# Modulated transformer block with indexed attention and gated feed-forward network

A Trainium2 kernel in Tile, and a series of changes to it. Each change is traced through the code, then its result is given.

The kernel walks a list `plan` of weight tiles. Each step loads a weight tile by DMA, splits it into a high and a low F32R part, and issues three matmuls per product into PSUM banks, with four slots under tag `mm` and four under tag `aux`. Side work such as rope, normalisation, index scores and merging lives in Python generators, which `run` resumes between steps according to the estimated clocks `now["pe"]` and `now["ve"]`. The framework gives each tile a slot at its first write and adds the semaphores that tracked dependencies need, two TensorE instructions getting queue order only, while the code fixes the order in which tiles of one tag are first written. The last part is the down projection, whose final `LAST` steps of the g = 1 pass are held back and issued block by block, so that each row block `t` can be normalised and stored while the next is multiplied.

## The inputs

The reference program's inputs, by name, type and shape:

~~~text
x: float32 [1, 512, 2048]
c: float32 [1, 2048]
w_mod: float32 [1, 2048, 12288]
b_mod: float32 [1, 12288]
g_pre_mix: float32 [1, 2048]
g_post_mix: float32 [1, 2048]
w_in: float32 [1, 2048, 8784]
gmlp_ln_g: float32 [1, 1024]
gmlp_ln_b: float32 [1, 1024]
gmlp_w_s: float32 [1, 8, 128, 128]
gmlp_b_s: float32 [1, 8, 128]
q_lat_norm_g: float32 [1, 512]
w_q_up: float32 [1, 512, 1024]
w_qidx_up: float32 [1, 512, 1024]
kidx_ln_g: float32 [1, 64]
kidx_ln_b: float32 [1, 64]
w_proj_a: float32 [1, 1024, 2048]
w_proj_b: float32 [1, 1024, 2048]
w_out: float32 [1, 2048, 2048]
g_pre_ffn: float32 [1, 2048]
g_post_ffn: float32 [1, 2048]
w_ffn_gate: float32 [1, 2048, 5632]
w_ffn_up: float32 [1, 2048, 5632]
w_ffn_down: float32 [1, 5632, 2048]
~~~

## The kernel

This version passes the check below. Parts that the changes do not touch are left out, as marked.

~~~python
from contextlib import ExitStack
import numpy as np
import concourse.bass as bass
import concourse.tile as tile
from concourse import mybir
from concourse.masks import make_identity
F32 = mybir.dt.float32
F32R = mybir.dt.float32r
I32 = mybir.dt.int32
AF = mybir.ActivationFunctionType
ALU = mybir.AluOpType
AX = mybir.AxisListType
P = 128
S = 512
D = 2048
KD = D // P
FF = 5632
KF = FF // P
H = 8
HI = 16
HT = 256
EPS = 1e-6
FILL = -3.3e38
MARK = -3.4028e38
NEG = -1e30
DMA_AHEAD = 4
SPLIT_AHEAD = 2
FILL_UNITS = 5
KA = 5
PREP_RATE = 0.6
MODS_M = 20
LAST = 4
EV_SLACK = 0.0
PE_SLACK = 0.3
V_GPM, V_GOM, V_GPF, V_GOF, V_QG, V_LG, V_LB, N_VEC = 0, 16, 32, 48, 64, 68, 76, 84
class Side:
    def __init__(self, name, gen):
        self.name, self.gen, self.hold, self.ready, self.done = name, gen, 0, 0.0, False
        self.kind, self.arg = "ev", 0.0
        self.advance()
    def advance(self):
        try:
            self.kind, self.arg = next(self.gen)
        except StopIteration:
            self.done = True
class Step:
    def __init__(self, src, mm, n=1024, dur=5.2, post=None, pre=None, cost=0.0):
        self.src, self.mm, self.n, self.dur, self.post, self.pre, self.cost = src, mm, n, dur, post, pre, cost
def build(tc, a, out):
    nc = tc.nc
    with ExitStack() as ctx:
        ctx.enter_context(tc.manual_schedule())
        body(ctx, tc, nc, a, out)
def body(ctx, tc, nc, a, out):
    PSUM = bass.MemoryType.PSUM
    sy, gq = nc.sync, nc.gpsimd
    def tt(o, x, y, op):
        nc.vector.tensor_tensor(out=o, in0=x, in1=y, op=op)
    def ts(o, x, s1, op0, s2=None, op1=None):
        kw = {} if op1 is None else {"op1": op1}
        nc.vector.tensor_scalar(out=o, in0=x, scalar1=s1, scalar2=s2, op0=op0, **kw)
    def stt(o, x, s, y, op0, op1, **kw):
        nc.vector.scalar_tensor_tensor(out=o, in0=x, scalar=s, in1=y, op0=op0, op1=op1, **kw)
    def act(o, x, f, **kw):
        nc.scalar.activation(o, x, f, **kw)
    def f32(t):
        return t.bitcast(F32)
    def split(src, h, l):
        nc.scalar.copy(h, src)
        tt(l, src, f32(h), ALU.subtract)
    def pool(name, side="left", **kw):
        return tc.alloc_tile_pool(name=name, bufs=1, side=side, **kw)
    const = ctx.enter_context(tc.tile_pool(name="const", bufs=1))
    wp = ctx.enter_context(tc.tile_pool(name="wp", bufs=1))
    pp = ctx.enter_context(tc.tile_pool(name="pp", bufs=1, space=PSUM))
    drp = ctx.enter_context(tc.tile_pool(name="drp", bufs=1, space=bass.MemoryType.DRAM))
    def ps_mm(name="ps"):
        return pp.tile([P, 512], F32, name=name, tag="mm", bufs=4)
    def ps_aux(name="pa"):
        return pp.tile([P, 512], F32, name=name, tag="aux", bufs=4)
    def banks(name):
        return [ps_mm(name) if i < 4 else ps_aux(name) for i in range(8)]
# ... lines 83 to 86 left out
    def start(name, gen):
        side.append(Side(name, gen))
        side[-1].ready = max(now["ve"], now["pe"]) + 1.0
        side.sort(key=lambda s: s.name in ("mods", "index"))
    def drain(*names):
        for s in list(side):
            while s.name in names and not s.done:
                if s.kind == "ev":
# ... lines 95 to 106 left out
    def fetch(i):
        raw = wp.tile([P, 1024], F32, name="wraw", tag="wraw", bufs=3)
        sy.dma_start(raw[:, :plan[i].n], plan[i].src)
        loaded[i] = raw
    def load(i):
        pump()
        if not stream and i < len(plan) and i not in loaded:
            fetch(i)
    stream, used = [], {"row": 0}
    def pump():
        while stream:
# ... lines 118 to 122 left out
            else:
                if len(mods.raw) >= used["row"] + 3:
                    return
                mods.load(i)
            stream.pop(0)
    def divide(i):
        if i < len(plan) and i not in parts:
            while i not in loaded:
                load(i)
            st, raw = plan[i], loaded[i]
            p, n = (wp, 3) if i < len(plan) - LAST + 3 else (E["p"], LAST - 3)
            h = p.tile([P, 1024], F32R, name="wh", tag="wh", bufs=n)
            l = p.tile([P, 1024], F32R, name="wl", tag="wl", bufs=n)
            split(raw[:, :st.n], h[:, :st.n], l[:, :st.n])
            parts[i] = (h, l)
    def ahead():
        return DMA_AHEAD if prepared["n"] == KD else DMA_AHEAD - 1
    def run():
        post, pcost = None, 0.0
        for i, st in enumerate(plan):
# ... lines 143 to 153 left out
            now["pe"] += st.dur
            for s in list(side):
                while not s.done and s.kind != "pe" and now["ve"] < now["pe"] - EV_SLACK:
                    now["ve"] += s.arg
# ... lines 158 to 163 left out
            free = 4 - sum(s.hold for s in side)
            for s in list(side):
                least, most = s.arg if s.kind == "pe" and isinstance(s.arg, tuple) else (s.arg, s.arg)
                if not s.done and s.kind == "pe" and least <= free and s.ready <= now["pe"] - PE_SLACK:
# ... lines 168 to 176 left out
    def mm3(ps, wh, wl, xh, xl, first, last):
        nc.tensor.matmul(ps, wl, xh, start=first, stop=False)
        nc.tensor.matmul(ps, wh, xh, start=False, stop=False)
        nc.tensor.matmul(ps, wh, xl, start=False, stop=last)
    def nat3(ps, xh, xl, wh, wl, first, last):
        nc.tensor.matmul(ps, xl, wh, start=first, stop=False)
        nc.tensor.matmul(ps, xh, wh, start=False, stop=False)
        nc.tensor.matmul(ps, xh, wl, start=False, stop=last)
    ident = const.tile([P, P], F32, name="ident")
    make_identity(nc, ident)
    ones = const.tile([P, P], F32, name="ones")
    nc.vector.memset(ones, 1.0)
    eps = const.tile([P, 1], F32, name="eps")
    nc.vector.memset(eps, EPS)
    vec = const.tile([P, N_VEC], F32, name="vec")
    bmod = const.tile([P, 96], F32, name="bmod")
    macc = const.tile([P, 2, 96], F32, name="macc")
    mod = const.tile([P, 96], F32, name="mod")
    gsm = const.tile([P, KD], F32, name="gsm")
    gsf = const.tile([P, KD], F32, name="gsf")
    gg = const.tile([P, 32], F32, name="gg")
    q_d = drp.tile([H, P, S], F32, name="q_d")
    k_d = drp.tile([H, P, S], F32, name="k_d")
    kn_d = drp.tile([8, P, 512], F32, name="kn_d")
    v_d = drp.tile([H, P, 4, P], F32, name="v_d")
    qi_d = drp.tile([3, 4, P, 512], F32R, name="qi_d")
    x1_d = drp.tile([4, P, D], F32, name="x1_d")
    gg_d = drp.tile([32, P], F32, name="gg_d")
    xpool = pool("xpool")
    Xh = xpool.tile([P, 2, KD, HT], F32R, name="Xh")
    Xl = xpool.tile([P, 2, KD, HT], F32R, name="Xl")
    def two(t):
        return t.rearrange("p (a t) -> p a t", a=2)
    def xm(t, k):
        return t[:, :, k, :]
    def xs(t, k, tok):
        return t[:, tok // 2, k, (tok % 2) * P:(tok % 2) * P + P]
    def rstd_cols(acc, nt):
        pc = ps_aux("pc")
        for t in range(nt):
            nc.tensor.matmul(pc[:, t:t + 1], acc[:, t * P:(t + 1) * P], ones[:, 0:1], start=True, stop=True)
        return pc
    def rstd_of(pc, nt, n, pl):
        r = pl.tile([P, 4], F32, name="rs", tag="rs", bufs=1)
        act(r[:, :nt], pc[:, :nt], AF.Sqrt, bias=eps[:, 0:1], scale=1.0 / n)
        nc.vector.reciprocal(out=r[:, :nt], in_=r[:, :nt])
        return r
    def row_of(r, nt):
        pb = ps_aux("pb")
        for t in range(nt):
            nc.tensor.matmul(pb[:, t * P:(t + 1) * P], r[:, t:t + 1].to_broadcast([P, P]), ident, start=True, stop=True)
        return pb
    def rstd_row(acc, nt, n, pl):
        return row_of(rstd_of(rstd_cols(acc, nt), nt, n, pl), nt)
    class Mods:
        def __init__(self, name, side_, queue, bufs):
            self.pool, self.queue, self.bufs = pool(name, side_), queue, bufs
            self.cb = self.pool.tile([P, D], F32, name="cb")
            self.raw = {}
        def load(self, i):
            self.raw[i] = []
            for hf in range(2):
                w = self.pool.tile([P, 1024], F32, name="modw", tag="modw", bufs=self.bufs)
                self.queue.dma_start(w, a["w_mod"][i, :, hf * 1024:(hf + 1) * 1024])
                self.raw[i].append(w)
        def half(self, i, hf):
            w = self.raw[i][hf]
            stt(w, w, 1.0, self.cb[:, hf * 1024:(hf + 1) * 1024], ALU.mult, ALU.mult, accum_out=macc[:, hf, i:i + 1])
        def end(self, i):
            stt(mod[:, i:i + 1], macc[:, 0, i:i + 1], macc[:, 1, i:i + 1], bmod[:, i:i + 1], ALU.add, ALU.add)
        def gen(self, rows, cost=2.0):
            rows = list(rows)
            if rows:
                self.load(rows[0])
# ... lines 251 to 258 left out
    vg = gp.tile([P, 4, 1024], F32, name="vg")
    u = gp.tile([P, 8, S], F32, name="u")
    mods = Mods("mp", "left", sy, 6)
    stp = pool("stp")
    xt = [stp.tile([P, 4, S], F32, name=f"xt{g}") for g in range(4)]
    rx = stp.tile([P, S], F32, name="rx")
    def xk(k):
        return xt[k // 4][:, k % 4, :]
    def row(i):
        mods.half(i, 0)
        mods.half(i, 1)
        mods.end(i)
        used["row"] += 1
        pump()
    def begin():
# ... lines 274 to 295 left out
        for k in range(KD):
# ... lines 297 to 300 left out
            sq = sums[k] if k < 2 else stp.tile([P, S], F32, name="sq", tag="sq", bufs=3)
            act(sq, xk(k), AF.Square)
            if k >= 2:
                tt(sums[k % 2], sums[k % 2], sq, ALU.add)
        tt(sums[0], sums[0], sums[1], ALU.add)
        pc = rstd_cols(sums[0], 4)
        row(16)
        r = rstd_of(pc, 4, D, stp)
        row(0)
        pb = row_of(r, 4)
        tt(xk(0), xk(0), pb, ALU.mult)
        nc.scalar.copy(rx, pb)
    def prep(k):
        if k:
            row(k)
        stt(gsm[:, k:k + 1], mod[:, 16 + k:17 + k], 1.0, vec[:, V_GPM + k:V_GPM + k + 1], ALU.add, ALU.mult)
        act(xk(k), xk(k), AF.Identity, bias=mod[:, k:k + 1], scale=gsm[:, k:k + 1])
        nc.scalar.copy(xm(Xh, k), two(xk(k)))
        if k and k + 1 < KD:
            mods.half(17 + k, 0)
        tt(xm(Xl, k), two(xk(k)), f32(xm(Xh, k)), ALU.subtract)
        if k == 0:
            divide(0)
            mods.half(17 + k, 0)
        if k + 1 < KD:
            mods.half(17 + k, 1)
            mods.end(17 + k)
            used["row"] += 1
            pump()
            tt(xk(k + 1), xk(k + 1), rx, ALU.mult)
    cur, E = {}, {}
    def natural8(w, key, ks, first, last, post=None, pre=None):
        for k in ks:
            def mm(h, l, k=k):
                if k == first:
                    cur[key] = banks(key)
                for c in range(2):
                    for t in range(4):
                        nat3(cur[key][c * 4 + t], xs(Xh, k, t), xs(Xl, k, t), h[:, c * 512:(c + 1) * 512],
                             l[:, c * 512:(c + 1) * 512], k == first, k == last)
# ... lines 341 to 344 left out
            def mm(h, l, k=k):
                if k == first:
                    cur[key] = banks(key)
                for m in range(8):
                    mm3(two(cur[key][m]), h[:, m * P:(m + 1) * P], l[:, m * P:(m + 1) * P], xm(Xh, k), xm(Xl, k),
                        k == first, k == last)
# ... lines 351 to 369 left out
            def mm(h, l, g=g):
                if g == 0:
                    key["ps"] = bank()
                o = two(key["ps"][:m]) if n == S else key["ps"][:m, :n]
                for j in range(8):
                    k = g * 8 + j
                    mm3(o, h[:, j * m:(j + 1) * m], l[:, j * m:(j + 1) * m], xh(k), xl(k), k == 0, k == ng * 8 - 1)
            plan.append(Step(src(g), mm, n=8 * m, dur=5.2 * n / S, pre=pre if g == 0 else None,
                             post=(lambda: done(key["ps"])) if g == ng - 1 else None))
    def hx(k):
        return xm(Xh, k)
    def lx(k):
        return xm(Xl, k)
    def xlhs(k, t):
        return xs(Xh, k, t), xs(Xl, k, t)
    def prep_by(n):
        while prepared["n"] < min(n, KD):
            prep(prepared["n"])
            prepared["n"] += 1
            if prepared["n"] == KD:
                start("mods", mods.gen(range(32, 32 + MODS_M)))
    def prep_rate(k, n):
        prepared["f"] += n
        while prepared["f"] >= 1.0:
            prepared["f"] -= 1.0
            prep_by(prepared["n"] + 1)
        prep_by(k + 2)
    def gv_half():
        for i in range(8):
            nc.scalar.copy(vg[:, i % 4, (i // 4) * 512:(i // 4) * 512 + 512], cur["gps"][i])
    def u_half():
        for i in range(8):
            nc.scalar.copy(u[:, i, :], cur["ups"][i])
    gw = {}
    def rope(pl, dst, src, heads, half, c, s):
        x1, x2 = src[:, :, 0:half], src[:, :, half:2 * half]
        tm = [pl.tile([P, 256], F32, name=f"rt{i}", tag=f"rt{i}", bufs=1) for i in range(4)]
        t1, t2, t3, t4 = [t[:, :heads * half].rearrange("p (h d) -> p h d", d=half) for t in tm]
        tt(t1, x2, s, ALU.mult)
        tt(t3, x1, c, ALU.mult)
        tt(t2, x1, s, ALU.mult)
        tt(t4, x2, c, ALU.mult)
        tt(dst[:, :, 0:half], t3, t1, ALU.subtract)
        tt(dst[:, :, half:2 * half], t4, t2, ALU.add)
    def tables(pl, *names):
        t = {}
        for n in names:
            t[n] = pl.tile([P, 4, 64 if n[3] == "q" else 16], F32, name=n)
            gq.dma_start(t[n], a[n])
        return t
    def rope_q(pl, tab, dst, src, t):
        rope(pl, dst.rearrange("p (h d) -> p h d", d=P), src.rearrange("p (h d) -> p h d", d=P), 4, 64,
             tab["cosq"][:, t:t + 1, :].to_broadcast([P, 4, 64]), tab["sinq"][:, t:t + 1, :].to_broadcast([P, 4, 64]))
    kx = {}
    def k_out():
# ... lines 425 to 428 left out
        for i in range(8):
            e.append(p.tile([P, 512], F32, name=f"kx{i}"))
# ... lines 431 to 434 left out
        def chain():
            for i in range(8):
                yield "ev", 2.2
                rope_q(p, tab, e[i], e[i], i % 4)
                gq.dma_start(kn_d[i], e[i])
        start("krope", chain())
        g = gw["p"] = pool("gw", "right")
        gw["bs"] = g.tile([P, 8, P], F32, name="bs")
        gw["ws"] = g.tile([P, 8, P], F32, name="ws")
        gw["trw"] = g.tile([P, P], F32, name="trw")
# ... lines 445 to 450 left out
    def gv_end():
        for i in range(8):
            v = vg[:, i % 4, (i // 4) * 512:(i // 4) * 512 + 512]
            tt(v, cur["gps2"][i], v, ALU.add)
        g, ws = gw["p"], gw["ws"]
        def ln():
            yield "ev", 2.0
            mk = g.tile([P, P], I32, name="mk")
            zero = g.tile([P, P], F32, name="zero")
# ... lines 460 to 463 left out
            mv = g.tile([P, 4, 2], F32, name="gmv")
            for t in range(4):
                act(vg[:, t, :], vg[:, t, :], AF.Gelu_apprx_tanh)
                yield "ev", 1.4
                st = g.tile([P, 2, 6], F32, name="gst", tag="gst", bufs=2)
# ... lines 469 to 471 left out
            sd = g.tile([P, 4], F32, name="gsd")
            rs = g.tile([P, 4], F32, name="grs")
            act(sd, mv[:, :, 1], AF.Sqrt, bias=eps[:, 0:1], scale=1.0)
            yield "ev", 0.2
            nc.vector.reciprocal(out=rs, in_=sd)
# ... lines 477 to 481 left out
    def u_end():
# ... lines 483 to 486 left out
        ya["h"] = ya["p"].tile([P, 8, S], F32R, name="ya_h")
        ya["l"] = ya["p"].tile([P, 8, S], F32R, name="ya_l")
        for m in range(8):
            tt(u[:, m, :], u[:, m, :], cur["ups2"][m], ALU.add)
        g, bs, ws = gw["p"], gw["bs"], gw["ws"]
        def sv():
            act(u[:, 0, :], u[:, 0, :], AF.Gelu_apprx_tanh)
            for w in range(8):
                yield "pe", 2
# ... lines 496 to 502 left out
                if w < 7:
                    act(u[:, w + 1, :], u[:, w + 1, :], AF.Gelu_apprx_tanh)
                t0 = g.tile([P, P], F32, name="t0", tag="t0", bufs=1)
                stt(t0, rw[:, :P], vec[:, V_LB + w:V_LB + w + 1], bs[:, w, :], ALU.mult, ALU.add)
                t1 = g.tile([P, 4, P], F32, name="t1", tag="t1", bufs=1)
                stt(t1, sv.rearrange("p (c t) -> p c t", t=P), vec[:, V_LG + w:V_LG + w + 1],
                    t0[:, None, :].to_broadcast([P, 4, P]), ALU.mult, ALU.add)
                t1 = t1.rearrange("p c t -> p (c t)")
                tt(t1, t1, u[:, w, :], ALU.mult)
                split(t1, ya["h"][:, w, :], ya["l"][:, w, :])
        start("sv", sv())
# ... lines 514 to 516 left out
    def ql_start():
        ql["g0"] = pool("gap0")
        ql["mg"] = [ql["g0"].tile([P, S], F32, name=f"mg{j}") for j in range(3)]
        p = ql["p"] = pool("qlp")
        ql["h"] = p.tile([P, 4, S], F32R, name="qlh")
        ql["l"] = p.tile([P, 4, S], F32R, name="qll")
        tp = ql["tp"] = pool("qtp", "right")
        ql["ac"] = tp.tile([P, S], F32, name="qac")
        ql["raw"] = ql["mg"][:3] + [tp.tile([P, S], F32, name="qraw")]
    def ql_done(m):
        def done(ps):
            raw = ql["raw"][m]
            nc.scalar.copy(raw, ps)
            if m == 0:
                act(ql["ac"], raw, AF.Square)
            else:
                sq = ql["tp"].tile([P, S], F32, name="qsq", tag="qsq", bufs=1)
                act(sq, raw, AF.Square)
                tt(ql["ac"], ql["ac"], sq, ALU.add)
            if m == 3:
                start("qln", qln())
        return done
    def qln():
# ... lines 540 to 546 left out
        for m in range(4):
# ... lines 548 to 550 left out
            nc.scalar.copy(ql["h"][:, m, :], raw)
            tt(ql["l"][:, m, :], raw, f32(ql["h"][:, m, :]), ALU.subtract)
    for m in range(4):
        ftile(lambda g, m=m: a["w_ql"][m, g], 2, hx, lx, ps_mm, ql_done(m), pre=ql_start if m == 0 else None)
    M = {}
    def m_start():
# ... lines 557 to 560 left out
        M["bias"] = [b.tile([P, P * (i + 1)], F32, name=f"bias{i}") for i in range(4)]
        kk = M["kkp"] = pool("kkp", "right")
        M["tri"] = kk.tile([P, P], F32, name="tri")
        M["idxw"] = kk.tile([P, 4, HI], F32, name="idxw")
        M["kk_h"] = kk.tile([P, S], F32R, name="kk_h")
        M["kk_l"] = kk.tile([P, S], F32R, name="kk_l")
        M["kip"] = pool("kip", "right")
        p = M["p"] = pool("kvp")
        for n in ("kidx_ln_g", "kidx_ln_b"):
            M[n] = p.tile([P, 64], F32, name=n)
# ... lines 571 to 573 left out
    def to_heads(dst_d, c, t, ps):
        o = M["p"].tile([P, 512], F32, name="kT", tag="kT", bufs=2)
        nc.scalar.copy(o, ps)
        gq.dma_start(dst_d[c * 4:(c + 1) * 4, :, t * P:(t + 1) * P].rearrange("h p t -> p h t"),
                     o.rearrange("p (h t) -> p h t", t=P))
    def ki_done(ps):
        kiT = ql["tp"].tile([P, S], F32, name="kiT", tag="qsq", bufs=1)[:80]
        nc.scalar.copy(kiT, ps[:80])
        def chain():
            while any(s.name in ("sv", "qln") and not s.done for s in side):
                yield "wait", 0.0
            yield "pe", 1
            kin = ps_aux("kin")
            for t in range(4):
                nc.tensor.transpose(kin[:, t * P:t * P + 80], kiT[:, t * P:(t + 1) * P], ident[:80, :80])
            m_start()
            p = M["p"]
            start("kt", kt_chain())
            yield "next", 0.0
            yield "ev", 2.2
            kv = kin.rearrange("p (t d) -> p t d", d=P)
            ts(M["idxw"], kv[:, :, 64:80], float(HI ** -0.5 * 64 ** -0.5), ALU.mult)
            mv = p.tile([P, 4, 2], F32, name="kmv")
            for t in range(4):
                st = p.tile([P, 6], F32, name="kst", tag="kst", bufs=2)
                nc.vector.bn_stats(out=st, in_=kv[:, t, 0:64])
                nc.vector.bn_aggr(out=mv[:, t, :], in_=st)
            sd = p.tile([P, 4], F32, name="ksd")
            rs = p.tile([P, 4], F32, name="krs")
            act(sd, mv[:, :, 1], AF.Sqrt, bias=eps[:, 0:1], scale=1.0)
            kn = M["kip"].tile([P, 4, 64], F32, name="kn")
            for t in range(4):
                ts(kn[:, t, :], kv[:, t, 0:64], mv[:, t, 0:1], ALU.subtract)
            yield "next", 1.4
            nc.vector.reciprocal(out=rs, in_=sd)
            for t in range(4):
                stt(kn[:, t, :], kn[:, t, :], rs[:, t:t + 1], M["kidx_ln_g"], ALU.mult, ALU.mult)
            tt(kn, kn, M["kidx_ln_b"][:, None, :].to_broadcast([P, 4, 64]), ALU.add)
            yield "next", 1.0
            rope(p, kn, kn, 4, 16, M["cosi"], M["sini"])
            yield "next", 1.0
            h = M["kip"].tile([P, 4, 64], F32R, name="knh")
            nc.scalar.copy(h, kn)
            two_ = [M["kip"].tile([P, 4, 2, 64], F32, name=f"ks{i}") for i in range(2)]
            for i in range(2):
                nc.scalar.copy(two_[0][:, :, i, :], f32(h))
            tt(two_[1][:, :, 0, :], kn, f32(h), ALU.subtract)
            nc.vector.tensor_copy(two_[1][:, :, 1, :], two_[1][:, :, 0, :])
            yield "pe", 2
# ... lines 623 to 631 left out
        def kt_chain():
            x, p = {}, M["p"]
            def fetch(i):
                if i < 8:
                    x[i] = p.tile([P, 512], F32, name="kn", tag="kn", bufs=2)
                    gq.dma_start(x[i], kn_d[i])
            fetch(0)
            yield "next", 0.0
            yield "next", 0.0
            for i in range(8):
                fetch(i + 1)
                yield "next", 0.0
                yield "pe", 1
                pt = ps_aux("kt")
                for hh in range(4):
                    nc.tensor.transpose(pt[:, hh * P:(hh + 1) * P], x[i][:, hh * P:(hh + 1) * P], ident)
                yield "ev", 0.1
                to_heads(k_d, i // 4, i % 4, pt)
        start("ki", chain())
    ftile(lambda g: a["w_ki"][g], 2, hx, lx, ps_aux, ki_done, m=80)
    def evac(ps):
# ... lines 653 to 655 left out
        for n, t in enumerate(ps):
            out_[t] = M["p"].tile([P, 512], F32, name="kev", tag="kev", bufs=4)
            nc.scalar.copy(out_[t], ps[t])
        return out_
    def rope_heads(dst_d, c, last=False):
        def done(ps):
# ... lines 662 to 664 left out
            def chain():
                for t0 in range(0, 4, 2):
                    rs = []
                    for t in range(t0, t0 + 2):
                        yield "ev", 2.2
                        x = p.tile([P, 512], F32, name="krope", tag="krope", bufs=3)
# ... lines 671 to 684 left out
    def v_done(c):
        def done(ps):
            for t, e in evac(ps).items():
                gq.dma_start(v_d[c * 4:(c + 1) * 4, :, t, :].rearrange("h p d -> p h d"),
                             e.rearrange("p (h d) -> p h d", d=P))
        return done
    def qi_done(c):
        def done(ps):
# ... lines 693 to 695 left out
            def chain():
                for t in ps:
# ... lines 698 to 702 left out
                    for g in range(2):
                        q = p.tile([P, 512], F32R, name="qs", tag="krope", bufs=3)
                        qs.append(q)
                        q = q.rearrange("p (h a d) -> p h a d", a=2, d=64)
                        nc.scalar.copy(q[:, :, 0, :], ev[:, g * 4:g * 4 + 4])
                        tt(q[:, :, 1, :], ev[:, g * 4:g * 4 + 4], f32(q[:, :, 0, :]), ALU.subtract)
                    yield "pe", 2
                    pt = [ps_aux("pt") for _ in range(2)]
# ... lines 711 to 715 left out
                    for g in range(2):
                        o = p.tile([P, 512], F32R, name="qiT", tag="kT", bufs=2)
# ... lines 718 to 724 left out
    def qlhs(k, t):
        return ql["h"][:, k, t * P:(t + 1) * P], ql["l"][:, k, t * P:(t + 1) * P]
    def index():
        def me():
            return [s for s in side if s.name == "index"][0]
# ... lines 730 to 734 left out
        low = ix.tile([P, P], F32, name="low")
        ts(low, tri, FILL / NEG, ALU.mult)
        m8 = ix.tile([P, 4, 8], F32, name="m8")
        todo = [(i, c * 2 + g) for c in range(2) for i in (3, 2, 1) for g in range(2)]
        gran = {}
        def fetch(n):
            if n < len(todo) and n not in gran and f"qi{todo[n][1] // 2}" in M:
                i, g = todo[n]
                gran[n] = ix.tile([P, 512], F32R, name="qT", tag="qT", bufs=2)
                gq.dma_start(gran[n], qi_d[i - 1, g])
        for c in range(2):
            while f"qi{c}" not in M:
                yield "wait", 0.0
            for f in range(2):
                fetch(c * 6 + f)
                yield "next", 0.0
            for n, i in enumerate((3, 2, 1)):
                w, acc = P * (i + 1), bias[i]
                h = 0
                while h < 8:
# ... lines 755 to 766 left out
                    for q in pl:
                        rl = ix.tile([P, S], F32, name="rl", tag="rl", bufs=3)
                        act(rl[:, :w], q[:, :w], AF.Relu)
                        sc = M["idxw"][:, i, c * 8 + h:c * 8 + h + 1]
                        if c == 0 and h == 0:
# ... lines 772 to 775 left out
        for i in range(1, 4):
            tt(bias[i][:, i * P:], bias[i][:, i * P:], low, ALU.add)
        for r in range(16):
            yield "ev", 3.0
# ... lines 780 to 786 left out
    def chunk(w, c, nk, lhs, toks, done, pre=None):
        natural4(lambda kk: a[w][c, kk], f"{w}{c}", nk, lhs, toks, done, pre)
    G = {}
    def g_start():
# ... lines 791 to 796 left out
        ql["mg"] += [G["gap"].tile([P, S], F32, name=f"mg{j}") for j in range(3, 14)]
        G["ybp"] = pool("ybp")
        G["yb"] = G["ybp"].tile([P, 8, S], F32, name="yb")
# ... lines 800 to 807 left out
        ql["mg"] += [g2.tile([P, S], F32, name=f"mg{j}") for j in range(14, KD)]
# ... lines 809 to 811 left out
    def attention():
# ... lines 813 to 816 left out
        def fetch(h):
            if h < H:
                t = [at.tile([P, S], F32, name=n, tag=n, bufs=2) for n in ("qh", "kh", "vh")]
                gq.dma_start(t[0], q_d[h])
                gq.dma_start(t[1], k_d[h])
                gq.dma_start(t[2].rearrange("p (t d) -> p t d", d=P), v_d[h])
                hd[h] = t
        def parts_(pr):
            return [(pr[0], 0), (pr[1], P * (pr[0] + 1))]
# ... lines 826 to 837 left out
        for s in range(len(units) + 2):
# ... lines 839 to 860 left out
            if s < len(units):
                pr = units[s][1]
                sc = soft[s] = at.tile([P, 640], F32, name="sc", tag="sc", bufs=2)
                mx = at.tile([P, 2], F32, name="mx", tag="mx", bufs=2)
                sm = at.tile([P, 2], F32, name="sm", tag="sm", bufs=2)
# ... lines 866 to 870 left out
                for j, (i, o) in enumerate(parts_(pr)):
                    w = P * (i + 1)
                    act(sc[:, o:o + w], sc[:, o:o + w], AF.Exp, bias=mx[:, j:j + 1], scale=1.0,
                        accum_out=sm[:, j:j + 1])
            if 1 <= s <= len(units):
                n = s - 1
                pT = trans[n] = at.tile([P, 640], F32, name="pT", tag="pT", bufs=2)
# ... lines 878 to 884 left out
    def gate(w, j, dst, pre=None):
        ftile(lambda g: a[w][j, g], 2, hx, lx, ps_mm, lambda ps: act(dst(), ps, AF.Tanh, scale=0.5), pre=pre)
    def project(w, j, dst, pre=None):
        def done(ps):
            stt(dst(), dst(), 1.0, ps, ALU.add, ALU.mult)
            if w == "w_proj_b":
                tt(ql["mg"][j], ql["mg"][j], dst(), ALU.add)
                merged(j)
        ftile(lambda g: a[w][j], 1, lambda k: two(ya["h"][:, k, :]), lambda k: two(ya["l"][:, k, :]), ps_mm, done,
              pre=pre)
    def gated_a(j):
        gate("w_ga", j, lambda j=j: ql["mg"][j])
        project("w_proj_a", j, lambda j=j: ql["mg"][j])
# ... lines 898 to 908 left out
    def gb_of(j):
        def tile_():
            if j not in gb:
                gb[j] = G["gbp"].tile([P, S], F32, name="gb", tag="gb", bufs=6)
            return gb[j]
        return tile_
    def b_start():
        drain("after")
        for h in range(H):
            split(G["yb"][:, h, :], ya["h"][:, h, :], ya["l"][:, h, :])
        G["ybp"].release()
        G["gbp"] = pool("gbp")
    def merged(j):
        if j == KD - 6:
            start("merge", merge_all())
        elif j > KD - 6:
            split(two(ql["mg"][j]), xm(Xh, j), xm(Xl, j))
    def merge_all():
        for j in range(KD - 5):
            yield "ev", 0.7
            split(two(ql["mg"][j]), xm(Xh, j), xm(Xl, j))
    first = True
    for j in list(range(KD - 5, KD)) + list(range(KD - 5)):
        gate("w_gb", j, gb_of(j), pre=b_start if first else None)
        first = False
        if j < KD - 5:
            project("w_proj_b", j, gb_of(j))
    for j in range(KD - 5, KD):
        project("w_proj_b", j, gb_of(j))
    O = {}
    def o_start():
        drain("merge", "mods")
        G["mods"].pool.release()
        G["g2"].release()
        G["gbp"].release()
        G["gap"].release()
        ql["g0"].release()
        ya["p"].release()
        O["p"] = p = pool("op")
        O["fp"] = [pool("fp0", "right")]
        stt(gg[:, 0:16], mod[:, 32:48], 0.5, vec[:, V_GOM:V_GOM + 16], ALU.mult, ALU.mult)
        tt(gg[:, 16:32], mod[:, 80:96], vec[:, V_GOF:V_GOF + 16], ALU.mult)
        stt(gsf, mod[:, 64:80], 1.0, vec[:, V_GPF:V_GPF + 16], ALU.add, ALU.mult)
        O["row"] = p.tile([P, D], F32, name="ggrow")
        def rows():
            yield "pe", 1
            pg = ps_aux("pg")
            nc.tensor.transpose(pg[:32, :P], gg, ident)
            yield "ev", 0.1
            e = p.tile([32, P], F32, name="gge")
            nc.scalar.copy(e, pg[:32, :P])
            gq.dma_start(gg_d, e)
            gq.dma_start(O["row"], gg_d[0:16].rearrange("a b -> (a b)").partition_broadcast(P))
        start("rows", rows())
    def mix_start(hf):
        p = O["p"]
        O["mix", hf] = p.tile([P, 2, D], F32, name="mix", tag="mix", bufs=2)
        O["ssq", hf] = p.tile([P, 2, 4], F32, name="ssq", tag="ssq", bufs=2)
    def x_load(hf, i):
        if i == 0:
            drain("mix")
            O["x", hf] = O["p"].tile([P, 2, D], F32, name="xn", tag="xn", bufs=1)
        t, c = i // 4, (i % 4) * 512
        gq.dma_start(O["x", hf][:, t, c:c + 512], a["x"][hf * 2 + t, :, c:c + 512])
    def mix_done(hf, g):
        mix, ssq = O["mix", hf], O["ssq", hf]
        for t in range(2):
            for c in range(2):
                ps, o = O["ps"][t, c], g * 1024 + c * 512
                junk = O["p"].tile([P, 512], F32, name="junk", tag="junk", bufs=2)
                act(junk, ps, AF.Square, scale=0.5, accum_out=ssq[:, t, g * 2 + c:g * 2 + c + 1])
                tt(mix[:, t, o:o + 512], ps, O["row"][:, o:o + 512], ALU.mult)
        if g == 1:
            start("mix", mix_chain(hf))
    def sum_of(ssq, p):
        s = p.tile([P, 1], F32, name="rc", tag="rc", bufs=4)
        nc.vector.reduce_sum(out=s, in_=ssq, axis=AX.X)
        return s
    def root(s):
        act(s, s, AF.Sqrt, bias=eps[:, 0:1], scale=1.0 / D)
    def inv(s):
        nc.vector.reciprocal(out=s, in_=s)
    def mix_chain(hf):
        p, mix, ssq, xn = O["p"], O["mix", hf], O["ssq", hf], O["x", hf]
        ss2 = p.tile([P, 2, 2], F32, name="ss2", tag="ss2", bufs=2)
        def part(x, t, c):
            return x[:, t, c * 1024:(c + 1) * 1024]
        def add(t, c):
            stt(part(mix, t, c), part(mix, t, c), r[t], part(xn, t, c), ALU.mult, ALU.add)
        def square(t, c):
            junk = p.tile([P, 1024], F32, name="junk2", tag="junk2", bufs=1)
            act(junk, part(mix, t, c), AF.Square, accum_out=ss2[:, t, c:c + 1])
            gq.dma_start(x1_d[hf * 2 + t][:, c * 1024:(c + 1) * 1024], part(mix, t, c))
        def norm(t):
            for c in range(2):
                act(part(xn, t, c), part(mix, t, c), AF.Copy, scale=r2[t][:, 0:1])
        yield "next", 0.2
        r, r2 = [sum_of(ssq[:, t, :], p) for t in range(2)], {}
        yield "next", 0.0
        root(r[0])
        root(r[1])
        yield "next", 1.4
        inv(r[0])
        inv(r[1])
        add(0, 0)
        yield "next", 1.2
        square(0, 0)
        add(0, 1)
        yield "next", 1.2
        square(0, 1)
        add(1, 0)
        yield "next", 1.2
        r2[0] = sum_of(ss2[:, 0, :], p)
        square(1, 0)
        add(1, 1)
        yield "next", 0.1
        root(r2[0])
        square(1, 1)
        yield "next", 0.2
        inv(r2[0])
        r2[1] = sum_of(ss2[:, 1, :], p)
        yield "next", 0.0
        root(r2[1])
        norm(0)
        yield "next", 0.1
        inv(r2[1])
        yield "next", 0.0
        norm(1)
        yield "next", 0.0
        for kk in range(0, KD, 4):
            yield "pe", 2
# ... lines 1040 to 1044 left out
            for j in range(4):
                yield "ev", 0.4
                k = kk + j
                h2 = p.tile([P, HT], F32, name="h2", tag="h2", bufs=2)
                act(h2, pt[j // 2][:, (j % 2) * HT:(j % 2) * HT + HT], AF.Identity, bias=mod[:, 48 + k:49 + k],
                    scale=gsf[:, k:k + 1])
                nc.scalar.copy(Xh[:, hf, k, :], h2)
                tt(Xl[:, hf, k, :], h2, f32(Xh[:, hf, k, :]), ALU.subtract)
    for hf in range(2):
        for g in range(2):
            for k in range(KD):
                def mm(h, l, hf=hf, g=g, k=k):
                    if k == 0:
                        O["ps"] = {(t, c): ps_mm("po") for t in range(2) for c in range(2)}
                    for t in range(2):
                        for c in range(2):
                            nat3(O["ps"][t, c], xs(Xh, k, hf * 2 + t), xs(Xl, k, hf * 2 + t),
                                 h[:, c * 512:(c + 1) * 512], l[:, c * 512:(c + 1) * 512], k == 0, k == KD - 1)
                def pre(hf=hf, g=g, k=k):
                    if hf == 0 and g == 0 and k == 0:
                        o_start()
                    if g == 0 and k == 8:
                        mix_start(hf)
                    if g == 1 and 4 <= k < 12:
                        x_load(hf, k - 4)
# ... lines 1070 to 1072 left out
    def hid_of(j):
        if j not in hid:
            hid[j] = O["fp"][-1].tile([P, S], F32, name=f"hid{j}")
        return hid[j]
    def unit(j, hf, pre=None):
        n, o = (S, 0) if hf is None else (HT, hf * HT)
        sg = {}
        def gate_done(ps):
            sg[0] = O["fp"][0].tile([P, S], F32, name="sg", tag="sg", bufs=2)
            act(sg[0][:, :n], ps[:, :n], AF.Silu)
        def up_done(ps):
            tt(hid_of(j)[:, o:o + n], sg[0][:, :n], ps[:, :n], ALU.mult)
        xh = hx if hf is None else lambda k: Xh[:, hf, k, :]
        xl = lx if hf is None else lambda k: Xl[:, hf, k, :]
        ftile(lambda g: a["w_ffn_gate"][j, g], 2, xh, xl, ps_mm, gate_done, n=n, pre=pre)
        ftile(lambda g: a["w_ffn_up"][j, g], 2, xh, xl, ps_mm, up_done, n=n)
    def f_start():
        drain("mix")
        O["p"].release()
        O["fp"].append(pool("fp1", "right"))
    for j in range(FILL_UNITS):
        unit(j, 0)
    for j in range(FILL_UNITS):
        unit(j, 1, f_start if j == 0 else None)
    for j in range(FILL_UNITS, KF):
        unit(j, None, (lambda: d_split(0)) if j == KF - 1 else None)
    def d_start():
        xpool.release()
        p = E["p"] = pool("dp")
        E["row"] = p.tile([P, D], F32, name="frow")
        gq.dma_start(E["row"], gg_d[16:32].rearrange("a b -> (a b)").partition_broadcast(P))
        E["f"] = p.tile([P, 4, 1024], F32, name="fo")
        E["ssq"] = p.tile([P, 4, 4], F32, name="fssq")
        E["sum"] = p.tile([P, 4], F32, name="fsum")
    def d_split(k):
        p, n = (E["p"], LAST) if "p" in E else (O["fp"][1], 1)
        hh = p.tile([P, S], F32R, name="hh", tag="hh", bufs=n)
        hl = p.tile([P, S], F32R, name="hl", tag="hl", bufs=n)
        split(hid[k], hh, hl)
        E[k] = hh, hl
    def f_of(t, g, c):
        return E["f"][:, t, c * 512:(c + 1) * 512] if g == 0 else hid[t * 2 + c]
    def x1_of(t, c):
        return hid[8 + t * 4 + c]
    def d_square(t, g, c):
        junk = E["p"].tile([P, 512], F32, name="junk", tag="junk", bufs=2)
        act(junk, E["ps"][t, c], AF.Square, accum_out=E["ssq"][:, t, g * 2 + c:g * 2 + c + 1])
    def d_scale(t, g, c):
        o = g * 1024 + c * 512
        tt(f_of(t, g, c), E["ps"][t, c], E["row"][:, o:o + 512], ALU.mult)
    def d_evac(t, g, c):
        d_square(t, g, c)
        d_scale(t, g, c)
    def d_mm(t, c, k, h, l):
        hh, hl = E[k]
        nat3(E["ps"][t, c], hh[:, t * P:(t + 1) * P], hl[:, t * P:(t + 1) * P], h[:, c * 512:(c + 1) * 512],
             l[:, c * 512:(c + 1) * 512], k == 0, k == KF - 1)
    def d_add(t, c, r):
        f, o = f_of(t, c // 2, c % 2), c * 512
        stt(f, f, r, x1_of(t, c), ALU.mult, ALU.add)
        sy.dma_start(out[t][:, o:o + 512], f)
    def d_end(t):
        d_square(t, 1, 1)
        r = E["p"].tile([P, 1], F32, name="rd", tag="rd", bufs=4)
        act(r, E["ssq"][:, t, 3:4], AF.Sqrt, bias=E["sum"][:, t:t + 1], scale=1.0 / D)
        for late in E.pop("late", ()):
            d_add(*late)
        inv(r)
        for c in range(3):
            d_add(t, c, r)
        d_scale(t, 1, 1)
        if t == 3:
            d_add(t, 3, r)
        E["late"] = [(t, 3, r)]
    def d_sum(t):
        s = E["sum"][:, t:t + 1]
        nc.vector.reduce_sum(out=s, in_=E["ssq"][:, t, 0:3], axis=AX.X)
        ts(s, s, 1.0 / D, ALU.mult, EPS, ALU.add)
    for g in range(2):
        for k in range(KF):
            def mm(h, l, g=g, k=k):
                if k == 0:
                    b = banks("dn")
                    E["ps"] = {(t, c): b[t * 2 + c] for t in range(4) for c in range(2)}
                if g == 0 or k < KF - LAST:
                    for t in range(4):
                        for c in range(2):
                            d_mm(t, c, k, h, l)
                    return
                E["w", k] = h, l
                for t in range(4 if k == KF - 1 else 0):
                    ks = range(KF - LAST, KF)
                    for c, kk in [(c, kk) for c in range(2) for kk in ks] if t else [(c, kk) for kk in ks for c in range(2)]:
                        d_mm(t, c, kk, *E["w", kk])
                    d_evac(t, 1, 0)
                    d_sum(t)
                    d_end(t)
            def pre(g=g, k=k):
                if g == 0 and k == 0:
                    d_start()
                    d_split(1)
                if k + 2 < KF:
                    d_split(k + 2)
                elif g == 0:
                    d_split(k + 2 - KF)
                if g == 1 and k in range(26, 30):
                    for c in range(4):
                        gq.dma_start(x1_of(k - 26, c), x1_d[k - 26][:, c * 512:(c + 1) * 512])
            def post(g=g):
                for t in range(4):
                    for c in range(2):
                        d_evac(t, 0, c)
            plan.append(Step(a["w_ffn_down"][g, k], mm, pre=pre, post=post if g == 0 and k == KF - 1 else None))
    begin()
    prep_by(1)
    run()
    E["p"].release()
    O["fp"][1].release()
    O["fp"][0].release()
def _rope(seq, dim):
    inv = (np.float32(1.0) / (np.float32(10000.0) ** (np.arange(0, dim, 2, dtype=np.float32) / np.float32(dim))))
    ang = np.arange(seq, dtype=np.float32)[:, None] * inv.astype(np.float32)[None, :]
    return np.cos(ang), np.sin(ang)
def _tiles(w, g=8, m=P):
    K, M = w.shape
    return w.reshape(K // (P * g), g, P, M // m, m).transpose(3, 0, 2, 1, 4).reshape(M // m, K // (P * g), P, g * m)
def _col(v, n):
    return np.asarray(v).reshape(n, P).T
# ... lines 1201 to 1240 left out
def program(shapes):
    import concourse.bacc as bacc
    nc = bacc.Bacc("TRN2", target_bir_lowering=False, num_devices=1)
    aps = {n: nc.dram_tensor(f"in_{n}_dram", s, F32, kind="ExternalInput").ap() for n, s in shapes.items()}
    out = nc.dram_tensor("out_0_dram", (4, P, D), F32, kind="ExternalOutput").ap()
    with tile.TileContext(nc) as tc:
        build(tc, aps, out)
    return nc
def kernel(**inputs):
    from concourse.bass_utils import run_bass_kernel_spmd
    arrays = layout(inputs)
    nc = program({n: v.shape for n, v in arrays.items()})
    r = run_bass_kernel_spmd(nc, [{f"in_{n}_dram": v for n, v in arrays.items()}], core_ids=[0])
    got = np.asarray(r.results[0]["out_0_dram"])
    return np.ascontiguousarray(got.reshape(1, S, D))
~~~

## The check

Each version is built for the chip and then run in the instruction-level simulator with its race detector on. The run must end, and the outputs must be finite and agree with the reference within bounds. A version can fail by a data race (a PSUM bank conflict among them), a semaphore race, a deadlock, NaN or inf, wrong values, a read of memory that it has not written, or a refusal by the build. The simulator fills memory that was never written with NaN and refuses most reads of bytes that still belong to an earlier tile. Tile gives a tile its slot at its first write; tiles of one tag take their slots in the order in which the code first writes them, while other ready work may be reordered; a deadlock over slots is found when the kernel is built.

## Change 1, to the kernel above

~~~diff
--- before.py
+++ after.py
@@ -1132,7 +1132,6 @@
         stt(f, f, r, x1_of(t, c), ALU.mult, ALU.add)
         sy.dma_start(out[t][:, o:o + 512], f)
     def d_end(t):
-        d_square(t, 1, 1)
         r = E["p"].tile([P, 1], F32, name="rd", tag="rd", bufs=4)
         act(r, E["ssq"][:, t, 3:4], AF.Sqrt, bias=E["sum"][:, t:t + 1], scale=1.0 / D)
         for late in E.pop("late", ()):
~~~

The change drops the `d_square(t, 1, 1)` call from `d_end`, leaving the Sqrt activation, the adds and the final scaling as they were. Two things are to be checked: whether column 3 of `E["ssq"]` for each `t` is written before the Sqrt in `d_end` reads it as input, and whether `E["sum"]` together with that input covers the squares of all four column blocks.

`E["ssq"]` is the [P, 4, 4] tile `fssq` from pool `dp`, and `d_square` fills column `g * 2 + c` through `accum_out`. For each `t`, the `post` of the g = 0 pass calls `d_evac(t, 0, c)` and fills columns 0 and 1. In the last step `d_evac(t, 1, 0)` fills column 2. Column 3 needs g = 1 and c = 1, and the removed line was the only such call.

`d_end(0)` still passes `E["ssq"][:, t, 3:4]` to the Sqrt as its input, with no write before it. `d_start` opens `dp` directly after `xpool.release()`, so the column lies in space that `xpool` and its `Xh` gave up. No write has claimed those bytes for `fssq`, and the simulator refuses the read at t = 0.

`d_sum` adds columns 0:3, multiplies by 1/D and adds `EPS`; the Sqrt was to add 1/D times column 3. The squares of the fourth block enter nowhere else. A chip would therefore take a root over leftover bytes and scale all four blocks of `t` wrongly.

Verdict: it reads memory that it has not written, or goes out of bounds.

Result: the version read memory that it had not written, or went out of bounds.

~~~text
RuntimeError: Attempt to read data for sbuf tensor fssq_16268 (id: 2154) accessed memory that's potentially conflicting with
  - Xh_94 (line 206, 
~~~

## Change 2, to the kernel above

~~~diff
--- before.py
+++ after.py
@@ -1114,15 +1114,12 @@
         return E["f"][:, t, c * 512:(c + 1) * 512] if g == 0 else hid[t * 2 + c]
     def x1_of(t, c):
         return hid[8 + t * 4 + c]
-    def d_square(t, g, c):
+    def d_evac(t, g, c):
+        ps = E["ps"][t, c]
+        o = g * 1024 + c * 512
         junk = E["p"].tile([P, 512], F32, name="junk", tag="junk", bufs=2)
-        act(junk, E["ps"][t, c], AF.Square, accum_out=E["ssq"][:, t, g * 2 + c:g * 2 + c + 1])
-    def d_scale(t, g, c):
-        o = g * 1024 + c * 512
-        tt(f_of(t, g, c), E["ps"][t, c], E["row"][:, o:o + 512], ALU.mult)
-    def d_evac(t, g, c):
-        d_square(t, g, c)
-        d_scale(t, g, c)
+        act(junk, ps, AF.Square, accum_out=E["ssq"][:, t, g * 2 + c:g * 2 + c + 1])
+        tt(f_of(t, g, c), ps, E["row"][:, o:o + 512], ALU.mult)
     def d_mm(t, c, k, h, l):
         hh, hl = E[k]
         nat3(E["ps"][t, c], hh[:, t * P:(t + 1) * P], hl[:, t * P:(t + 1) * P], h[:, c * 512:(c + 1) * 512],
@@ -1132,18 +1129,14 @@
         stt(f, f, r, x1_of(t, c), ALU.mult, ALU.add)
         sy.dma_start(out[t][:, o:o + 512], f)
     def d_end(t):
-        d_square(t, 1, 1)
         r = E["p"].tile([P, 1], F32, name="rd", tag="rd", bufs=4)
         act(r, E["ssq"][:, t, 3:4], AF.Sqrt, bias=E["sum"][:, t:t + 1], scale=1.0 / D)
         for late in E.pop("late", ()):
             d_add(*late)
         inv(r)
-        for c in range(3):
+        for c in range(4 if t == 3 else 2):
             d_add(t, c, r)
-        d_scale(t, 1, 1)
-        if t == 3:
-            d_add(t, 3, r)
-        E["late"] = [(t, 3, r)]
+        E["late"] = [(t, c, r) for c in range(2, 4)]
     def d_sum(t):
         s = E["sum"][:, t:t + 1]
         nc.vector.reduce_sum(out=s, in_=E["ssq"][:, t, 0:3], axis=AX.X)
@@ -1166,6 +1159,7 @@
                         d_mm(t, c, kk, *E["w", kk])
                     d_evac(t, 1, 0)
                     d_sum(t)
+                    d_evac(t, 1, 1)
                     d_end(t)
             def pre(g=g, k=k):
                 if g == 0 and k == 0:
~~~

The change folds `d_square` and `d_scale` into `d_evac`, evacuates the last block before `d_end`, and postpones two output blocks per `t` instead of one. Two things are to be checked: whether every block of `out` is added and stored exactly once with its own inverted `r`, and whether column 3 of `E["ssq"]` is written before the Sqrt in `d_end` reads it.

In `d_end(t)` the popped list holds `(t - 1, 2, r)` and `(t - 1, 3, r)`, and `range(4 if t == 3 else 2)` then adds the blocks of `t` itself. At t = 0 the pop yields the empty default and two blocks are stored; t = 1 and t = 2 store four each; t = 3 stores two late ones and four of its own. That is 2 + 4 + 4 + 6 = 16, each block once, and the list set at t = 3 is never popped. Tag `rd` has four slots for four `r` tiles, and a postponed `r` was inverted in the preceding `d_end`. The adds read `E["f"]` for blocks 0 and 1 and one of `hid[0]` to `hid[7]` for blocks 2 and 3, apart from the `x1_of` tiles at `hid[8]` to `hid[23]`.

The last step now issues `d_evac(t, 1, 0)`, `d_sum(t)`, `d_evac(t, 1, 1)`, `d_end(t)`. The third call writes column 1 * 2 + 1 = 3 before the Sqrt reads it, and the framework orders that tracked pair. `d_sum` reads only columns 0:3, all filled earlier, so the root covers four columns.

Verdict: it passes the check.

Result: the version passed the check.

## Change 3, on top of change 2

~~~diff
--- before.py
+++ after.py
@@ -919,21 +919,21 @@
         G["ybp"].release()
         G["gbp"] = pool("gbp")
     def merged(j):
-        if j == KD - 6:
+        if j == KD - 4:
             start("merge", merge_all())
-        elif j > KD - 6:
+        elif j > KD - 4:
             split(two(ql["mg"][j]), xm(Xh, j), xm(Xl, j))
     def merge_all():
-        for j in range(KD - 5):
+        for j in range(KD - 3):
             yield "ev", 0.7
             split(two(ql["mg"][j]), xm(Xh, j), xm(Xl, j))
     first = True
-    for j in list(range(KD - 5, KD)) + list(range(KD - 5)):
+    for j in list(range(KD - 3, KD)) + list(range(KD - 3)):
         gate("w_gb", j, gb_of(j), pre=b_start if first else None)
         first = False
-        if j < KD - 5:
+        if j < KD - 3:
             project("w_proj_b", j, gb_of(j))
-    for j in range(KD - 5, KD):
+    for j in range(KD - 3, KD):
         project("w_proj_b", j, gb_of(j))
     O = {}
     def o_start():
~~~

The change reduces from five to three the `w_gb` gates computed ahead of their projections, and moves the start of `merge_all` and its range to match. Two things are to be checked: whether every gate's reads of `Xh` and `Xl` are issued before the first merge split overwrites them, and whether all sixteen `ql["mg"]` tiles are split exactly once before the output projection reads them.

`ftile` appends steps to `plan` in code order. The first loop appends the `w_gb` gates 13, 14 and 15, then gate j followed by projection j for j = 0 to 12, and the second loop appends projections 13 to 15. `merge_all` starts in `merged(12)`, which is called from the `done` of projection 12, and gate 12 stands before that projection. All 16 `w_gb` gates are thus issued before any split into `Xh` or `Xl`. The three projections that remain read `ya["h"]` and `ya["l"]`, so they are untouched by the overwriting.

`merge_all` runs over `range(KD - 3)`, which is j = 0 to 12. For j = 13, 14 and 15, `j > KD - 4` sends `merged` straight to `split`. That makes 13 + 3 = 16 splits, no index twice, and each follows the `tt` that adds `dst()` into `ql["mg"][j]`.

Only three steps are left to pace the 13 splits of the generator, but `o_start`, called in the `pre` of the first output step, calls `drain("merge", "mods")`, whose loop runs while the chain is not done. The output matmuls are issued after it.

Verdict: it passes the check.

Result: the version passed the check.

## Change 4, to the kernel above

~~~diff
--- before.py
+++ after.py
@@ -919,21 +919,21 @@
         G["ybp"].release()
         G["gbp"] = pool("gbp")
     def merged(j):
-        if j == KD - 6:
+        if j == KD - 4:
             start("merge", merge_all())
-        elif j > KD - 6:
+        elif j > KD - 4:
             split(two(ql["mg"][j]), xm(Xh, j), xm(Xl, j))
     def merge_all():
-        for j in range(KD - 5):
+        for j in range(KD - 3):
             yield "ev", 0.7
             split(two(ql["mg"][j]), xm(Xh, j), xm(Xl, j))
     first = True
-    for j in list(range(KD - 5, KD)) + list(range(KD - 5)):
+    for j in list(range(KD - 3, KD)) + list(range(KD - 3)):
         gate("w_gb", j, gb_of(j), pre=b_start if first else None)
         first = False
-        if j < KD - 5:
+        if j < KD - 3:
             project("w_proj_b", j, gb_of(j))
-    for j in range(KD - 5, KD):
+    for j in range(KD - 3, KD):
         project("w_proj_b", j, gb_of(j))
     O = {}
     def o_start():
~~~

The change holds three `w_gb` gates instead of five for the closing projections and shifts the thresholds in `merged` and `merge_all` accordingly. Two things are to be checked: whether the `gb` tiles alive at once fit the six slots of their tag, and whether `merge_all` begins only after the last gate that reads `Xh` and `Xl` has been issued.

A `gb` tile is first written by the Tanh in the `done` of its gate and last read by `tt(ql["mg"][j], ql["mg"][j], dst(), ALU.add)` in its projection. Gates 13, 14 and 15 come first and keep three tiles until the end. Each j from 0 to 12 adds one tile, and projection j follows gate j in `plan`, so four tiles are live in code order against `bufs=6`. The seventh first write is `gb[3]`; by then projections 0, 1 and 2 stand ahead of it, and each of them ends the use of a slot. No write waits for a reader that comes later.

`merged` calls `start("merge", merge_all())` at j = `KD - 4` = 12, inside the `done` of projection 12. The last gate in the list is gate 12, one entry before that projection, so every read of `Xh` and `Xl` by a `w_gb` gate has been issued. The framework then holds each split until those tracked reads are finished. Indices 0 to 12 go through `merge_all` and 13 to 15 directly, which gives 16 splits.

Verdict: it passes the check.

Result: the version passed the check.

## Change 5, on top of change 2

~~~diff
--- before.py
+++ after.py
@@ -590,7 +590,7 @@
             p = M["p"]
             start("kt", kt_chain())
             yield "next", 0.0
-            yield "ev", 2.2
+            yield "ev", 3.5
             kv = kin.rearrange("p (t d) -> p t d", d=P)
             ts(M["idxw"], kv[:, :, 64:80], float(HI ** -0.5 * 64 ** -0.5), ALU.mult)
             mv = p.tile([P, 4, 2], F32, name="kmv")
@@ -604,7 +604,6 @@
             kn = M["kip"].tile([P, 4, 64], F32, name="kn")
             for t in range(4):
                 ts(kn[:, t, :], kv[:, t, 0:64], mv[:, t, 0:1], ALU.subtract)
-            yield "next", 1.4
             nc.vector.reciprocal(out=rs, in_=sd)
             for t in range(4):
                 stt(kn[:, t, :], kn[:, t, :], rs[:, t:t + 1], M["kidx_ln_g"], ALU.mult, ALU.mult)
~~~

The change joins two stages of the `ki` chain by removing the yield before the reciprocal of `sd`, and raises the preceding evacuation cost to 3.5. Two things are to be checked: whether the reciprocal into `rs` is ordered after the Sqrt that writes `sd`, and whether the shifted interleaving with `kt_chain` keeps every tile written before it is read and the `aux` banks within four.

`act(sd, mv[:, :, 1], AF.Sqrt, ...)` stands before `nc.vector.reciprocal(out=rs, in_=sd)` in one generator, with the four `ts` into `kn` between them. The yield carried no tile; it declared a cost and handed control back to the loop that resumes the chain. The Sqrt is on ScalarE and the reciprocal on VectorE, and the framework records the read of `sd` after its write and makes VectorE wait. For this pair the joined order can cost a stall but not a wrong value.

The joined lines read `sd`, `rs`, `kn` and two tables that `m_start()` created earlier in the same chain. They touch no tile of `kt_chain`: this `kn` is in `M["kip"]`, while the other is in `M["p"]` with two slots. There `fetch(i + 1)` in trip i leaves `x[i]` and `x[i + 1]` live, which is two.

For the banks, `kin` is one, and all its reads, the four `ts` last, stand before the removed yield, so none of them moves later in the chain. `kt_chain` takes one `pt` per trip, which `to_heads` copies out. `run` admits a `"pe"` stage only with `least <= free`, where `free` is 4 minus the holds.

Verdict: it passes the check.

Result: the version passed the check.

## Change 6, on top of change 2

~~~diff
--- before.py
+++ after.py
@@ -29,7 +29,7 @@
 KA = 5
 PREP_RATE = 0.6
 MODS_M = 20
-LAST = 4
+LAST = 5
 EV_SLACK = 0.0
 PE_SLACK = 0.3
 V_GPM, V_GOM, V_GPF, V_GOF, V_QG, V_LG, V_LB, N_VEC = 0, 16, 32, 48, 64, 68, 76, 84
@@ -1105,7 +1105,7 @@
         E["ssq"] = p.tile([P, 4, 4], F32, name="fssq")
         E["sum"] = p.tile([P, 4], F32, name="fsum")
     def d_split(k):
-        p, n = (E["p"], LAST) if "p" in E else (O["fp"][1], 1)
+        p, n = (E["p"], 3) if "p" in E else (O["fp"][1], 1)
         hh = p.tile([P, S], F32R, name="hh", tag="hh", bufs=n)
         hl = p.tile([P, S], F32R, name="hl", tag="hl", bufs=n)
         split(hid[k], hh, hl)
~~~

The change raises `LAST` to 5, deferring one more down-projection step, and fixes the slot count of `hh` and `hl` in `E["p"]` at 3. Two things are to be checked: whether those slots cover every split still awaiting its deferred matmuls, and whether the `wh` and `wl` slots of `wp` and `E["p"]` together hold all the weights kept in `E["w", k]`.

`KF - LAST` is 44 - 5 = 39, so in the g = 1 pass steps 39 to 42 only store `E["w", k] = h, l`, and the matmuls of `kk` 39 to 43 are all issued in step 43. Each reads the pair `E[kk]`. `pre` at step k calls `d_split(k + 2)`: steps 37, 38 and 39 write `hh` for 39, 40 and 41, and the three slots are full. `pre` at step 40 calls `d_split(42)`, whose `nc.scalar.copy(h, src)` needs a fourth.

The `hh` of 39, 40 and 41 are last read at `t` = 3 of step 43. The kernel is traced inside `tc.manual_schedule()`, so TensorE keeps its matmuls in the order in which the code writes them, and the `t` = 0 list, which includes `kk` = 42, comes first. That matmul waits for the `hh` of 42, which waits for one of the three slots. The circle is closed.

The weights do fit: `wp` takes three deferred steps and `E["p"]` takes `LAST - 3` = 2. `hl` is equally short, but `split` writes `h` first.

Verdict: it deadlocks.

Result: the version deadlocked.

~~~text
DeadlockException: Deadlock detected!
Tile hh_19162 (needed by I-19164, InstTensorCopy from kernel.py::69) is waiting for a slot of tag 'hh' (without tag= or offset=, a tile's tag is its name) of pool 'dp' (bufs=3); all of that tag's slots are held by hh_19084, hh_19118, hh_19152.
If the tiles on a line above must be live at the same time, raise bufs= for their tag or give some of them another tag.
  line 1246, in kernel: nc = program({n: v.shape for n, v in arrays.items()})
  line 1240, in program: with tile.TileContext(nc) as tc:
~~~

## Change 7, to the kernel above

~~~diff
--- before.py
+++ after.py
@@ -29,7 +29,7 @@
 KA = 5
 PREP_RATE = 0.6
 MODS_M = 20
-LAST = 4
+LAST = 3
 EV_SLACK = 0.0
 PE_SLACK = 0.3
 V_GPM, V_GOM, V_GPF, V_GOF, V_QG, V_LG, V_LB, N_VEC = 0, 16, 32, 48, 64, 68, 76, 84
~~~

The change lowers `LAST` to 3, which shortens the deferred tail of the down projection and the slot counts derived from it. Two things are to be checked: whether `divide` never takes a tile from `E["p"]` with the count `LAST - 3`, and whether three slots each for `hh`, `hl`, `wh` and `wl` hold all the tiles that are live at once.

With `LAST` = 3 the test in `divide` becomes `i < len(plan) - 3 + 3`, and the enclosing `if` already demands `i < len(plan)`. The branch with `E["p"]` and a count of 0 is never taken, and every `wh` and `wl` comes from `wp` with three slots.

`KF - LAST` is 41, so steps 41, 42 and 43 of the g = 1 pass are the deferred ones. Their weights need three slots, and the one for step 43 takes the place of step 40, whose matmuls are issued in step 40 itself because 40 < 41. No step follows 43, so nothing asks for a fourth.

For `hh` and `hl`, `pre` at step k splits k + 2, so k, k + 1 and k + 2 are live and k - 1 has been multiplied in its own step: three tiles in three slots. At step 41 these are 41, 42 and 43, exactly the deferred ones, and the later `pre` calls of g = 1 split nothing more. Step 43 then covers `range(41, 44)` from the stored `E["w", kk]`, so every term reaches its bank.

Verdict: it passes the check.

Result: the version passed the check.

## Change 8, on top of change 2

~~~diff
--- before.py
+++ after.py
@@ -29,7 +29,7 @@
 KA = 5
 PREP_RATE = 0.6
 MODS_M = 20
-LAST = 4
+LAST = 5
 EV_SLACK = 0.0
 PE_SLACK = 0.3
 V_GPM, V_GOM, V_GPF, V_GOF, V_QG, V_LG, V_LB, N_VEC = 0, 16, 32, 48, 64, 68, 76, 84
~~~

The change raises `LAST` to 5, so the last five down-projection steps are deferred and the slot counts computed from `LAST` grow with it. Two things are to be checked: whether the enlarged `dp` pool fits in SBUF beside `wp`, `const` and the `hid` tiles, and whether the slots for `hh`, `hl`, `wh` and `wl` cover all five deferred steps until the final step's matmuls.

In `dp`, `LAST` = 5 gives five slots of 2 KiB each for `hh` and `hl` (20 KiB), and two slots of 4 KiB each for `wh` and `wl` (16 KiB). With `frow` 8, `fo` 16, `junk` 4 and small tiles, that is about 64.2 KiB per partition. `wp` holds nine tiles of 4 KiB, 36 KiB. The 44 `hid` tiles are 88 KiB, `sg` is 4 and the early `hh` and `hl` in `O["fp"][1]` are 4. `const` is about 3.1. The sum is near 199.3 KiB, and the Trainium skill, page "SBUF — State Buffer", gives about 208 KiB usable.

`KF - LAST` is 39, so steps 39 to 43 wait for the matmuls of step 43. `pre` at step 41 splits 43, and then 39 to 43 are live: five pairs in five slots, since 38 was multiplied in its own step. `divide` sends plan indices below `len(plan)` - 2 to `wp`, so 39, 40 and 41 fill its three slots and 42 and 43 fill the two in `E["p"]`. Nothing needs a slot after 43.

Verdict: it passes the check.

Result: the version passed the check.
